# A change to a kernel

A Trainium2 kernel in raw Bass. Each change is traced through the code before it is run; then its result is given, and at the end why.

## The inputs

From the reference program:

~~~python
D_MODEL = 1024
BATCH = 1
SEQ = 512
DEPTH = 4
DEC_BATCH = 8
DEC_SEQ = 4
PAST_LEN = 256
PAGE_SIZE = 128
N_MIXERS = 3
N_HG_LAYERS = (DEPTH + 2) // 3
N_AT_LAYERS = (DEPTH + 1) // 3
N_RW_LAYERS = DEPTH // 3
HG_HEADS = 8
HG_DK = 128
HG_DV = D_MODEL // HG_HEADS
HG_FDIM = HG_HEADS * HG_DK
HG_CHUNK = 64
HG_F_MIN = 1e-30
AT_HEADS = 8
AT_HD = D_MODEL // AT_HEADS // 2
AT_QBLK = 128
SUBLN_EPS = 1e-5
RW_HEAD = 64
RW_HEADS = D_MODEL // RW_HEAD
RW_DECAY_LORA = 64
RW_AAA_LORA = 64
RW_GATE_LORA = 128
RW_GN_EPS = 64e-5
D_FF = 256 * ((8 * D_MODEL + 3 * 256 - 1) // (3 * 256))
RMS_EPS = 1e-6
kernel_name = 'hybrid_hgrn2_diffattn_rwkv7_decode_step'
~~~

The reference program's inputs, by name, type and shape:

~~~text
x_prompt: float32 [1, 512, 1024]
x_sample: float32 [8, 4, 1024]
cache_k: float32 [1, 20, 128, 8, 128]
cache_v: float32 [1, 20, 128, 8, 128]
page_table: int32 [8, 2]
state_hgrn: float32 [2, 8, 8, 128, 128]
state_rwkv: float32 [1, 8, 16, 64, 64]
state_shift: float32 [1, 8, 1024]
norm_mix: float32 [4, 1024]
norm_ffn: float32 [4, 1024]
final_norm: float32 [1024]
ffn_w_in: float32 [4, 1024, 5632]
ffn_w_out: float32 [4, 2816, 1024]
hg_w_in: float32 [2, 1024, 4096]
hg_lb_raw: float32 [4, 1024]
hg_norm: float32 [2, 1024]
hg_w_out: float32 [2, 1024, 1024]
at_w_in: float32 [1, 1024, 3072]
at_lam: float32 [1, 4, 64]
at_subln: float32 [1, 128]
at_w_out: float32 [1, 1024, 1024]
rw_mix: float32 [1, 6, 1024]
rw_w_rkv: float32 [1, 3, 1024, 1024]
rw_w0: float32 [1, 1024]
rw_w1: float32 [1, 1024, 64]
rw_w2: float32 [1, 64, 1024]
rw_a0: float32 [1, 1024]
rw_a1: float32 [1, 1024, 64]
rw_a2: float32 [1, 64, 1024]
rw_g1: float32 [1, 1024, 128]
rw_g2: float32 [1, 128, 1024]
rw_k_k: float32 [1, 1024]
rw_k_a: float32 [1, 1024]
rw_r_k: float32 [1, 16, 64]
rw_ln_w: float32 [1, 1024]
rw_ln_b: float32 [1, 1024]
rw_w_o: float32 [1, 1024, 1024]
~~~

## The kernel

This version passes the check below. Parts that the changes do not touch are left out, as marked.

~~~python
import math
from contextlib import ExitStack
import numpy as np
import concourse.bass as bass
from concourse import mybir
F32 = mybir.dt.float32
I32 = mybir.dt.int32
F32R = mybir.dt.float32r
ALU = mybir.AluOpType
ACT = mybir.ActivationFunctionType
AX = mybir.AxisListType
D = 1024
P = 128
KC = D // P
# ... lines 15 to 17 left out
NT = NP_TOK + NS_TOK
HALF = NT // 2
# ... lines 20 to 26 left out
HEADS = 8
# ... lines 28 to 34 left out
F_MIN = 1e-30
# ... lines 36 to 44 left out
V_MIX, V_FFN, V_FIN, V_HG, V_RWMIX = 0, 4, 8, 9, 11
# ... lines 46 to 61 left out
def constants():
# ... lines 63 to 91 left out
        both = np.where(key < PAST, past, np.where(own, -(tt - new % TB).astype(np.float64), NEG))
# ... lines 93 to 96 left out
    put("signs", np.concatenate([part == 0, part == 1], 1))
# ... lines 98 to 106 left out
    put("low", s > u)
# ... lines 108 to 111 left out
    up, low, inc = same & (sb_ < sa), same & (sb_ > sa), same & (sb_ <= sa)
    masks32 = np.zeros((P, 5 * NS_TOK))
    for i0 in (0, HD):
        masks32[i0:i0 + NS_TOK] = np.stack([up, low, up, inc, inc], 1).reshape(NS_TOK, -1)
# ... lines 116 to 143 left out
    for layer in range(depth):
# ... lines 145 to 151 left out
def build(nc, T, depth=DEPTH):
    UB = unit_bases(depth)
    with ExitStack() as ctx:
        def sb(name, shape, dt=F32):
            return ctx.enter_context(nc.sbuf_tensor(name, shape, dt))
        S = Semaphores(nc, ctx)
# ... lines 158 to 161 left out
        O = sb("o", [P, KC * NT])
# ... lines 163 to 169 left out
        scratch = sb("scratch", [P, 4])
# ... lines 171 to 177 left out
        PS = ctx.enter_context(nc.psum_tensor("ps", [P, 8, 512], F32))
        x3 = X[:, :].rearrange("p (c t) -> p c t", c=KC)
        h3 = H[:, :].rearrange("p (c t) -> p c t", c=KC)
        o3 = O[:, :].rearrange("p (c t) -> p c t", c=KC)
        vec3 = vec[:, :].rearrange("p (v c) -> p v c", v=NV)
        def const(name, rows=P):
            o, w = CO[name]
            return consts[0:rows, o:o + w]
        def slot(k, c):
            return ring[:, k * SLOT + c * P:k * SLOT + (c + 1) * P]
        def acc(k):
            return PS[:, 2 * k:2 * k + 2, 0:HALF]
# ... lines 190 to 196 left out
        hh, hl = (ar.take(KC * NT) for _ in range(2))
# ... lines 198 to 210 left out
        nm_acc = ar.take(NT)
        nm_sq = [ar.take(NT) for _ in range(2)]
        ar = Arena(arena_t, ARENA)
        ar.take(shared)
        hg_sgp, hg_sgn, hg_qs, hg_qr = (ar.take(NT) for _ in range(4))
        hg_v, hg_gs = ar.take(NT + NS_TOK), ar.take(NT)
        hg_f, hg_q, hg_qp, hg_ks = (ar.take(w) for w in (NT, NT, NT, NT + NS_TOK))
# ... lines 218 to 242 left out
        def at_const(name):
            o, w = CO[name]
            return at_c[:, o - NCONST:o - NCONST + w]
# ... lines 246 to 248 left out
        c_slope, c_gain, c_sign, c_nlam = cell[:, 10:11], cell[:, 11:12], cell[:, 12:13], cell[:, 13:14]
# ... lines 250 to 297 left out
        norms = []
        for layer in range(depth):
            norms += [f"n{layer}m"] + [f"n{layer}o"] * (layer % 3 == 0) + [f"n{layer}f"]
        norms += ["nfin"]
        def norm_name(layer, which):
            return f"n{layer}{which}"
        def nth(name):
            return norms.index(name)
# ... lines 306 to 312 stand in the diff
            if which == "f":
                return "ff_x", 2 * KC * layer + KC + CREDITS["ff_x"]
            if layer % 3 == 0:
                return "hg_x", KC * (layer // 3) + CREDITS["hg_x"]
            if layer == LAYER_AT:
                return "at_x", CREDITS["at_x"]
            return "rw_x", CREDITS["rw_x"]
        @block.sync
        def _(sp):
# ... lines 322 to 333 left out
            def units(src, width, ubase, off, count, first=False):
# ... lines 335 to 341 left out
                if first:
                    for k in range(2, SLOTS):
                        load(0, k, False)
                with sp.Fori(1 if first else 0, count // 4) as i:
# ... lines 346 to 349 left out
            def attention_units(layer):
# ... lines 351 to 369 left out
                sp.wait_ge(S("norm_rms"), nth(norm_name(layer, "m")) + 1)
# ... lines 371 to 427 left out
        def _(pe):
            def unit(k, a, rhs, blocks=KC, start=True, stop=True):
                for c in range(blocks):
                    for hf in range(2):
                        mm = pe.matmul(PS[:, 2 * a + hf, 0:HALF], slot(k, c), rhs(c, hf),
                                       start=start and c == 0, stop=stop and c == blocks - 1)
                return mm
            def from_h(c, hf):
                return h3[:, c, hf * HALF:(hf + 1) * HALF]
# ... lines 437 to 447 stand in the diff
                    for hf in range(2):
                        o = c * NT + hf * HALF
                        mm = pe.matmul(PS[:, 2 * a + hf, 0:HALF], part[:, ws], rhs[:, o:o + HALF],
                                       start=start and n == 0, stop=stop and n == 2)
                return mm
            def feed_forward(layer):
                name = norm_name(layer, "f")
# ... lines 455 to 462 left out
                for s in range(2):
                    unit0, block0 = 2 * HU * layer + HU * s, FC * layer + FU * s
                    def up(i, par, begin=False):
# ... lines 466 to 470 left out
                        for g in range(2):
                            pe.wait_ge(S("ff_wl"), i * 4 + (unit0 + 2 * par + g + 1))
                            if begin and not s and par and g:
                                pe.wait_ge(S("norm_rms"), nth(name) + 1)
                            first = begin and not s and par == 0
                            product(2 * par + g, g, ff_hh, ff_hl, KC, "ff_hl" if first and not g else None, KC * layer)
                            if first and g:
                                norm(name, 3)
# ... lines 479 to 490 left out
            def hgrn(layer):
# ... lines 492 to 494 left out
                def project(h, first, last, head0=False):
                    for n in range(first, last):
# ... lines 497 to 500 left out
                        if head0 and k == 0:
                            pe.wait_ge(S(L + "hl"), 2 * KC * j + c + 1)
                        mm = block_product(k % 2, k % 2, c, hh, hl, c == 0, c == KC - 1)
# ... lines 504 to 515 left out
                def mix(h, more):
# ... lines 517 to 523 left out
                    pe.wait_ge(S(L + "state"), h + 1)
                    for c in range(NCH):
                        pe.transpose(PS[:, 6, c * P:(c + 1) * P], hg_v[:, c * P:(c + 1) * P], const("ident"))
                    pe.transpose(PS[0:2 * NS_TOK, 7, 0:P], hg_v[:, NP_TOK:NT + NS_TOK], const("ident")).then_inc(S(L + "vt_mm"), 1)
                    ahead(3)
                    pe.wait_ge(S(L + "vt_ev"), h + 1)
                    for n in range(LEVELS):
                        if n:
                            ahead(3 if n in (1, 4) else 2)
                        pe.wait_ge(S(L + "lvl"), h * (LEVELS + 1) + n + 1)
                        q = hg_q if n == 0 else hg_qp
                        for c in range(NCH):
                            mm = level_products(n, 4 + n % 2, c, hg_ks[:, c * P:(c + 1) * P], q[:, c * P:(c + 1) * P])
                        if n <= 2:
                            mm = pe.matmul(PS[0:NS_TOK, 7 - n % 2, 0:NS_TOK], hg_ks[:, NP_TOK:NT],
# ... lines 539 to 547 left out
                    pe.wait_ge(S(L + "lvl"), (h + 1) * (LEVELS + 1))
                    for c in range(NCH):
                        pe.transpose(PS[:, 6, c * P:(c + 1) * P], hg_ks[:, c * P:(c + 1) * P], const("ident"))
                    pe.transpose(PS[0:2 * NS_TOK, 7, 0:P], hg_ks[:, NP_TOK:NT + NS_TOK], const("ident")).then_inc(S(L + "kt_mm"), 1)
# ... lines 552 to 566 left out
                    for b in range(NB):
                        rows = slice(b % 4 * NS_TOK, (b % 4 + 1) * NS_TOK)
                        pe.matmul(PS[rows, 5, P:2 * P], hg_qx[:, b * NS_TOK:(b + 1) * NS_TOK], hg_s0[:, b * P:(b + 1) * P],
                                  start=b < 4, stop=b > 4, skip_group_check=True)
                    pe.matmul(PS[0:NS_TOK, 5, P:2 * P], hg_ats[0:NS_TOK, :], hg_vts[0:NS_TOK, :], start=False, stop=True,
                              skip_group_check=True).then_inc(S(L + "smp_mm"), 1)
# ... lines 573 to 578 left out
                    pe.matmul(PS[:, 5, 0:NS_TOK], hg_os, const("stack"), start=True, stop=True).then_inc(S(L + "o_mm"), 1)
                    ahead(6)
                def out_block(m, c):
# ... lines 582 to 584 left out
                    if m == 0:
                        pe.wait_ge(S(L + "hl"), 2 * KC * j + KC + c + 1)
                    mm = block_product(m % 4, m % 2, c, hh, hl, c == 0, c == KC - 1)
# ... lines 588 to 590 left out
                if layer == 0:
                    pe.wait_ge(S("consts_in"), 16 * NCONST_LOADS)
                norm(norm_name(layer, "m"), 2)
                project(j * HEADS, KC, 4 * KC)
                pe.wait_ge(S("norm_rms"), nth(norm_name(layer, "m")) + 1)
# ... lines 596 to 608 stand in the diff
                for m in range(KC):
                    if m >= len(accs):
                        pe.wait_ge(S(L + "x"), h * KC + (m - len(accs) + 1) + 1)
                    if m == 0:
                        loaded((base + d) % 4, h, base + d)
                    for hf in range(2):
                        mm = pe.matmul(PS[:, 2 * accs[m % len(accs)] + hf, 0:HALF], slot((base + d) % 4, m),
                                       rhs[:, hf * HALF:(hf + 1) * HALF], start=True, stop=True)
                    mm.then_inc(S(L + "out_mm") if m < KC - 1 else S("unit_done"), 1)
            def attention(layer):
                ident = const("ident")
                def keys(h, first, last, x_in=False):
                    for c in range(first, last):
# ... lines 622 to 627 left out
                        mm = block_product(1, 0, c, hh, hl, c == 0, c == KC - 1)
                    if last == KC:
                        mm.then_inc(S("unit_done"), 1)
                def queries(h, first, last, head0=False):
                    for c in range(first, last):
# ... lines 633 to 636 left out
                        mm = block_product(0, 1, c, hh, hl, c == 0, c == KC - 1)
                    if last == KC:
                        mm.then_inc(S("unit_done"), 1)
                def values(h, first, last, more):
                    for c in range(first, last):
# ... lines 642 to 644 left out
                        mm = block_product(0, 2, c, hh, hl, c == 0, c == KC - 1)
                    if last == KC:
                        mm.then_inc(S("unit_done"), 2 if more else 1)
                def out_block(m, c):
# ... lines 649 to 657 left out
                    mm = block_product(m % 4, m % 2, c, hh, hl, c == 0, c == KC - 1)
                    if c == KC - 1:
                        mm.then_inc(S("unit_done"), 1)
                def mix(h, more):
# ... lines 662 to 753 left out
                    for half in range(2):
                        hs = slice(half * P, (half + 1) * P)
                        pe.matmul(PS[:, 6, hs], at_atn[0:NS_TOK, hs], at_vts[0:NS_TOK, :], start=True, stop=False,
                                  skip_group_check=True)
                        for pg in range(PAGES):
                            for g in range(4):
                                o, k0 = (half * PAGES + pg) * 16 + g * TB, ((4 * half + g) * PAGES + pg) * P
                                mm = pe.matmul(PS[NS_TOK * g:NS_TOK * g + TB, 6, hs], at_att[:, o:o + TB], at_vc[:, k0:k0 + P],
                                               start=False, stop=pg == PAGES - 1, skip_group_check=True)
# ... lines 763 to 772 left out
                norm(norm_name(layer, "m"), 2)
# ... lines 774 to 782 left out
            def rwkv(layer):
                base = UB[layer, "mix"]
                ident, blocks = const("ident"), const("blocks")
                norm(norm_name(layer, "m"), 0)
                def unit_block(n, c):
# ... lines 788 to 794 left out
                    mm = block_product(n % 2, n % 2, c, hh, hl, c == 0, c == KC - 1)
# ... lines 796 to 802 left out
                def over_tokens(a, w, src):
                    for hf in range(2):
                        mm = pe.matmul(PS[:, 2 * a + hf, 0:HALF], w, src[:, hf * HALF:(hf + 1) * HALF], start=True, stop=True)
                    return mm
                def by_chunk(bank, a, b, one_group=False, n0=0):
                    for n in range(n0, N2):
                        cs = slice(n * C2, (n + 1) * C2)
                        for hd in rw_heads:
                            mm = pe.matmul(PS[hd, bank, cs], a[hd, cs], b[hd, cs], start=n == 0 or not one_group,
                                           stop=not one_group, skip_group_check=one_group)
                    return mm
                def by_chunk_more(bank, a, b, stop=False):
                    for n in range(N2):
                        cs = slice(n * C2, (n + 1) * C2)
                        for hd in rw_heads:
                            mm = pe.matmul(PS[hd, bank, cs], a[hd, cs], b[hd, cs], start=False, stop=stop, skip_group_check=True)
                    return mm
                def hidden_wa():
                    pe.wait_ge(S("rw_xm"), KC + 2)
                    pe.wait_ge(S("rw_lw_in"), 16)
                    for c in range(KC):
                        for hf in range(2):
# ... lines 825 to 926 left out
                def sample_u(h):
                    s = h % 2
                    pe.wait_ge(S(f"rw_s0_in{s}"), 16 * (h // 2 + 1))
                    for rows, hd in zip(rw_rows, rw_heads):
                        pe.matmul(PS[hd, 7, 0:NS_TOK], rw_hvs[s][rows, :], rw_xts[s][rows, :], start=True, stop=False,
                                  skip_group_check=True)
# ... lines 933 to 979 left out
                def pair(h):
# ... lines 981 to 1039 left out
                    for c in range(1, N2):
# ... lines 1041 to 1048 left out
                        for hd in rw_heads:
                            pe.matmul(PS[hd, 4, cs], st[hd, :], r[hd, cs], start=False, stop=True, skip_group_check=True)
# ... lines 1051 to 1061 left out
                def out_block(m, c):
# ... lines 1063 to 1071 left out
                    mm = block_product((0, 3, 1, 2)[m % 4], m % 2, c, hh, hl, c == 0, c == KC - 1)
# ... lines 1073 to 1108 left out
            for last in range(2):
                if last:
                    pe.wait_ge(S("norm_sq"), KC * nth("nfin") + KC)
                else:
                    pe.wait_ge(S("norm_acc"), sums("nfin") + KC - 2)
                src = nm_sq[(KC - 1) % 2] if last else nm_acc
                for q in range(4):
                    mm = pe.matmul(PS[q * 32:(q + 1) * 32, 0, 0:NT // 4], const("ones")[:, 0:32], src[:, q * (NT // 4):(q + 1) * (NT // 4)],
                                   start=not last, stop=bool(last), skip_group_check=True)
            mm.then_inc(S("norm_ssq"), 1)
            pe.wait_ge(S("fin_r"), 1)
            for q in range(4):
                rows = slice(q * 32, (q + 1) * 32)
                mm = pe.matmul(PS[:, 4 + q, 0:NT // 4], const("ones")[rows, :], rstd[rows, 0:NT // 4], start=True, stop=True)
            mm.then_inc(S("fin_mm"), 1)
        @block.scalar
        def _(act):
            def square(name, src, c):
                if c > 2:
                    act.wait_ge(S("norm_acc"), sums(name) + c - 2)
                act.activation(nm_sq[c % 2] if c else nm_acc, src[:, c, :], ACT.Square).then_inc(S("norm_sq"), 1)
            def root(name, a):
                act.wait_ge(S("norm_ssq"), nth(name) + 1)
                act.activation(halves(rstd[:, :]), acc(a), ACT.Sqrt, scale=1.0 / D, bias=scratch[:, 0:1])\
                   .then_inc(S("norm_rms"), 1)
            def high(L, gain, src, dst, c):
                act.activation(dst[:, c * NT:(c + 1) * NT], src[:, c, :], ACT.Copy, scale=vec3[:, gain, c:c + 1])\
                   .then_inc(S(L + "hh"), 1)
# ... lines 1137 to 1161 left out
            def after_feed_forward(layer, c):
                x_sem, x0 = x_ready(layer, "f")
                act.wait_ge(S(x_sem), x0 + c + 1)
                if layer + 1 < depth and (layer + 1) % 3 == 0:
                    high("hg_", V_MIX + layer + 1, x3, hh, c)
                    if c >= KC - 2:
                        hg_split(layer + 1, (layer + 1) // 3 * HEADS, c - (KC - 2))
                if layer + 1 == LAYER_AT:
                    high("at_", V_MIX + layer + 1, x3, hh, c)
# ... lines 1171 to 1174 left out
                square(norm_name(layer + 1, "m") if layer + 1 < depth else "nfin", x3, c)
            def feed_forward(layer):
                base = UB[layer, "ff"]
                for s in range(2):
                    block0 = FC * layer + FU * s
                    def up(i, par, width, begin=False):
                        n = HU * s + 2 * par
                        first = begin and not s and par == 0
                        done(base, i, n)
                        ff_split(layer, i, n + 2, width)
                        if first:
                            done(base, i, n + 1)
                            ff_split(layer, i, n + 3, width)
                            root(norm_name(layer, "f"), 3)
                        act.wait_ge(S("ff_g"), i * 2 + (par + 1 + block0))
                        act.activation(ff_gate[par], ff_gate[par], ACT.Silu).then_inc(S("ff_silu"), 1)
                        if not first:
# ... lines 1192 to 1208 left out
            def hgrn(layer):
# ... lines 1210 to 1212 left out
                name_o = norm_name(layer, "o")
                def raw(h, k, first=False):
                    done(base, h, k)
                    hg_split(layer, h, k + 2)
                    if first and k == 0:
                        root(norm_name(layer, "m"), 2)
                    if k == 0:
                        act.wait_ge(S(L + "dr_f"), h + 1)
                        act.activation(hg_sgn, hg_sgp, ACT.Sigmoid, scale=-1.0)
                        act.activation(hg_sgp, hg_sgp, ACT.Sigmoid).then_inc(S(L + "ev_f"), 1)
                    if k == 1:
                        act.wait_ge(S(L + "dr_q"), h + 1)
                        act.activation(hg_qs, hg_qr, ACT.Sigmoid).then_inc(S(L + "ev_q"), 1)
# ... lines 1226 to 1228 left out
                def mix(h, more):
# ... lines 1230 to 1235 left out
                    else:
                        for c in range(KC - 1):
                            high(L, V_HG + j, o3, hh, c)
                    act.wait_ge(S(L + "lvl"), h * (LEVELS + 1) + SMALL + 2)
# ... lines 1240 to 1250 left out
                    if not more:
                        high(L, V_HG + j, o3, hh, KC - 1)
                    act.wait_ge(S("norm_acc"), h + (sums(name_o) - j * HEADS))
                    act.activation(nm_sq[0], O[:, bass.ds((h - j * HEADS) * NT, NT)], ACT.Square).then_inc(S("norm_sq"), 1)
# ... lines 1255 to 1260 left out
                mix((j + 1) * HEADS - 1, False)
                for m in range(KC):
                    act.wait_ge(S("unit_done"), UB[layer, "out"] + m + 1)
                    if m < KC - 2:
                        hg_split(layer, (j + 1) * HEADS, m + 2)
# ... lines 1266 to 1272 stand in the diff
                base = UB[layer, "mix"]
                act.wait_ge(S("col_dve"), 2)
                act.activation(c_lam[:, 2:4], c_lam[:, 0:2], ACT.Exp).then_inc(S("col_act"), 1)
                root(norm_name(layer, "m"), 2)
                at_split(layer, 0, 2)
# ... lines 1278 to 1282 left out
                def out_high(c):
                    act.activation(hh[:, c * NT:(c + 1) * NT], o3[:, c, :], ACT.Copy).then_inc(S("at_hh"), 1)
# ... lines 1285 to 1355 left out
                for m in range(KC):
# ... lines 1357 to 1362 left out
                    square(norm_name(layer, "f"), x3, m)
            def rwkv(layer):
                base = UB[layer, "mix"]
                root(norm_name(layer, "m"), 0)
                def high_part(src, c):
                    act.activation(hh[:, c * NT:(c + 1) * NT], of_pair(src, c), ACT.Copy).then_inc(S("rw_hh"), 1)
# ... lines 1369 to 1442 left out
                def pair(h):
                    s, n, g = h % 2, h + 1, h - 1
                    more, former = n < HEADS, g >= 0
                    def state(c):
# ... lines 1447 to 1479 left out
                    state(0)
# ... lines 1481 to 1483 left out
                    state(1)
                    if more:
                        matrix(n)
                    for c in range(2, 6):
                        state(c)
                    sample_u(h)
                    state(6)
                    state(7)
# ... lines 1492 to 1508 left out
                act.activation(halves(rw_hwa[0:HD, :]), PS[0:HD, 4:6, 0:HALF], ACT.Tanh).then_inc(S("rw_hidden"), 1)
                act.activation(halves(rw_hwa[HD:P, :]), PS[HD:P, 4:6, 0:HALF], ACT.Copy).then_inc(S("rw_hidden"), 1)
# ... lines 1511 to 1548 left out
                for m in range(KC):
# ... lines 1550 to 1555 left out
                    square(norm_name(layer, "f"), x3, m)
            for c in range(KC):
# ... lines 1558 to 1561 left out
                high("hg_", V_MIX, x3, hh, c)
# ... lines 1563 to 1568 left out
            act.wait_ge(S("norm_ssq"), nth("nfin") + 1)
            act.activation(rstd[:, 0:NT // 4], PS[:, 0, 0:NT // 4], ACT.Sqrt, scale=1024.0 / D, bias=scratch[:, 1:2])\
               .then_inc(S("norm_rms"), 1)
        @block.vector
        def _(dve):
            def factor(name):
                dve.wait_ge(S("norm_rms"), nth(name) + 1)
                dve.reciprocal(rstd[:, :], rstd[:, :])
                dve.drain()
            def add_squares(name, c):
                if c:
                    dve.wait_ge(S("norm_sq"), KC * nth(name) + c + 1)
                    dve.drain()
                    dve.tensor_tensor(nm_acc, nm_acc, nm_sq[c % 2], ALU.add).then_inc(S("norm_acc"), 1)
            def low(L, count, gain, src, hi, lo, c):
                cs = slice(c * NT, (c + 1) * NT)
                dve.wait_ge(S(L + "hh"), count + c + 1)
                dve.scalar_tensor_tensor(lo[:, cs], src[:, c, :], vec3[:, gain, c:c + 1], hi[:, cs].bitcast(F32),
                                         ALU.mult, ALU.subtract).then_inc(S(L + "hl"), 1)
# ... lines 1588 to 1607 left out
            def after_mixer(layer, c):
                low("ff_", KC * layer, V_FFN + layer, x3, ff_hh, ff_hl, c)
                add_squares(norm_name(layer, "f"), c)
            def after_feed_forward(layer, c):
                if layer + 1 < depth and (layer + 1) % 3 == 0:
                    j = (layer + 1) // 3
                    low("hg_", 2 * KC * j, V_MIX + layer + 1, x3, hh, hl, c)
                    if c >= KC - 2:
                        hg_rest(layer + 1, j * HEADS, c - (KC - 2))
                if layer + 1 == LAYER_AT:
                    low("at_", 0, V_MIX + layer + 1, x3, hh, hl, c)
# ... lines 1619 to 1622 left out
                if layer + 1 < depth:
                    add_squares(norm_name(layer + 1, "m"), c)
                else:
                    if c == 0:
                        dve.memset(scratch[:, 1:2], 1024.0 * RMS_EPS)
                    if c < KC - 1:
                        add_squares("nfin", c)
            def feed_forward(layer):
                base = UB[layer, "ff"]
                for s in range(2):
                    block0 = FC * layer + FU * s
                    def up(i, par, width, begin=False):
                        n = HU * s + 2 * par
                        first = begin and not s and par == 0
                        if first:
                            ff_rest(layer, i, n + 2, width)
                            ff_rest(layer, i, n + 3, width)
                            factor(norm_name(layer, "f"))
# ... lines 1641 to 1643 left out
                        if not first:
# ... lines 1645 to 1647 left out
                        if not first:
# ... lines 1649 to 1663 left out
                    for m in range(KC):
                        dve.wait_ge(S("unit_done"), base + n0 + m + 1)
                        xm = halves(X[:, m * NT:(m + 1) * NT])
                        dve.tensor_tensor(xm, xm, acc(2 + m % 2), ALU.add).then_inc(S("ff_x"), 1)
# ... lines 1668 to 1671 left out
            def hgrn(layer):
                L = "hg_"
                j = layer // 3
                name_o = norm_name(layer, "o")
                base = UB[layer, "mix"] - 4 * HEADS * j
                def evict(h, k):
                    dst, drained = ((hg_sgp, "dr_f"), (hg_qr, "dr_q"), (hg_v[:, 0:NT], "dr_v"), (hg_gs, "dr_g"))[k]
# ... lines 1679 to 1681 left out
                    if k == 2:
                        last = dve.tensor_tensor(hg_v[:, NT:NT + NS_TOK], PS[:, 1, HALF - NS_TOK:HALF], rstd[:, NP_TOK:NT], ALU.mult)
# ... lines 1684 to 1690 left out
                dve.tensor_scalar(oml, lb, -1.0, 1.0, ALU.mult, ALU.add)
                hg_rest(layer, j * HEADS, 2)
                factor(norm_name(layer, "m"))
                dve.memset(nm_acc, 0.0)
                for k in range(4):
                    evict(j * HEADS, k)
                    if k < 2:
                        hg_rest(layer, j * HEADS, k + 3)
                def mix(h, more):
                    dve.tensor_copy(scratch[:, 1:2], lbt[:, bass.ds(h - j * HEADS, 1)])
                    dve.tensor_copy(scratch[:, 3:4], lbs[:, bass.ds(h + (layer - j) * KC, 1)])
# ... lines 1702 to 1712 stand in the diff
                        hg_vts[0:2 * NS_TOK, :].unsqueeze(1).to_broadcast([2 * NS_TOK, NB // 2, P]),
                        const("bmask", 2 * NS_TOK)[:, 0:NB // 2].unsqueeze(2).to_broadcast([2 * NS_TOK, NB // 2, P]),
                        ALU.mult).then_inc(S(L + "vx"), 1)
                    dprev, doff = hg_f, 0
                    for n in range(LEVELS):
                        dve.drain()
                        dve.wait_ge(S(L + "lvl_mm"), h * LEVELS + n + 1)
                        if n == 0:
                            dve.tensor_tensor(hg_qp, hg_q, hg_f, ALU.mult).then_inc(S(L + "lvl"), 1)
                        else:
# ... lines 1723 to 1726 left out
                            kv = hg_ks[:, 0:size].rearrange("p (m a b) -> p m a b", a=2, b=blk)
# ... lines 1728 to 1733 left out
                            dve.tensor_tensor(kv[:, :, 0, :], kv[:, :, 0, :],
                                              dv[:, :, 1:2].to_broadcast([P, m, blk]), ALU.mult).then_inc(S(L + "lvl"), 1)
                            if n == 2:
                                ds_ = dn[:, NP_TOK // 4:NT // 4]
                            if n == 3:
                                dve.tensor_copy(hg_ks[:, NT:NT + NS_TOK], hg_ks[:, NP_TOK:NT])
# ... lines 1740 to 1762 left out
                        if not more and n < KC - 1:
                            low(L, 2 * KC * j + KC, V_HG + j, o3, hh, hl, n)
# ... lines 1765 to 1767 left out
                    for c in range(1, NCH):
                        dve.drain()
                        st = dve.scalar_tensor_tensor(hg_s[:, c * P:(c + 1) * P], hg_s[:, (c - 1) * P:c * P],
                                                      dprev[:, c:c + 1], PS[:, 5, c * P:(c + 1) * P], ALU.mult, ALU.add)
                    st.then_inc(S(L + "s"), 1)
                    if more:
                        evict(h + 1, 2)
                    dve.wait_ge(S(L + "ev_g"), h + 1)
                    dve.wait_ge(S(L + "o_mm"), h + 1)
# ... lines 1777 to 1782 stand in the diff
                                                      PS[:, 6 + b // 4, (b % 4) * P:(b % 4 + 1) * P], ALU.mult, ALU.add)
# ... lines 1784 to 1794 stand in the diff
                dve.wait_ge(S(L + "st_free"), HEADS * (j + 1) + 1)
                for m in range(KC):
                    if m < KC - 2:
                        hg_rest(layer, (j + 1) * HEADS, m + 2)
                    else:
                        ff_rest(layer, 0, m - (KC - 2), D)
# ... lines 1801 to 1803 left out
                    dve.tensor_tensor(halves(hg_f), acc(m % 4), halves(rstd[:, :]), ALU.mult)
                    dve.drain()
                    xm = X[:, m * NT:(m + 1) * NT]
                    dve.tensor_tensor(xm, xm, hg_f, ALU.add).then_inc(S(L + "x"), 1)
                    after_mixer(layer, m)
            def add_rows(L, h, base, d, accs, layer=None):
                if layer is not None:
                    ff_rest(layer, 0, 0, D)
                for m in range(KC):
# ... lines 1813 to 1817 left out
                    dve.tensor_tensor(xm, xm, acc(accs[m % len(accs)]), ALU.add).then_inc(S(L + "x"), 1)
                    if layer is not None and m:
                        low("ff_", KC * layer, V_FFN + layer, x3, ff_hh, ff_hl, m - 1)
                if layer is not None:
                    low("ff_", KC * layer, V_FFN + layer, x3, ff_hh, ff_hl, KC - 1)
                    ff_rest(layer, 0, 1, D)
                    for c in range(KC):
                        add_squares(norm_name(layer, "f"), c)
            def attention(layer):
# ... lines 1827 to 1832 left out
                dve.reduce_sum(c_lam[:, 1:2], lv[:, 2, :], AX.X).then_inc(S("col_dve"), 1)
                dve.memset(c_sub, SUBLN_EPS)
                dve.memset(at_qx, 0.0)
                dve.tensor_scalar(c_gain, subln[:, :], 1.0 - LAM_INIT, None, ALU.mult)
                dve.wait_ge(S("col_act"), 2)
                dve.tensor_tensor(c_nlam, c_lam[:, 3:4], c_lam[:, 2:3], ALU.subtract)
# ... lines 1839 to 1847 stand in the diff
                def key_evict(h, first=False):
                    dve.wait_ge(S("unit_done"), h * 4 + (base + 1))
                    if not first:
                        dve.wait_ge(S("at_kv_free"), h)
                    dve.tensor_tensor(halves(at_k), acc(1), halves(rstd[:, :]), ALU.mult).then_inc(S("at_ev_k"), 1)
# ... lines 1853 to 1861 left out
                def mix(h, more):
                    def biased(n):
# ... lines 1864 to 1866 left out
                        dve.scalar_tensor_tensor(sb_, dist[:, NP_TOK - keys:].unsqueeze(1).to_broadcast([P, 2, keys]), c_slope,
                                                 PS[:, 4:6, 0:keys], ALU.mult, ALU.add).then_inc(S("at_scored"), 1)
# ... lines 1869 to 1872 left out
                    def mixed(n):
# ... lines 1874 to 1878 left out
                        dve.tensor_tensor(c_rl[par][:, 1:2], c_rl[par][:, 1:2], c_nlam, ALU.mult)
                        dve.tensor_scalar(p0, p0, c_rl[par][:, 0:1], None, ALU.mult)
                        dve.drain()
                        dve.scalar_tensor_tensor(p0, p1, c_rl[par][:, 1:2], p0, ALU.mult, ALU.add).then_inc(S("at_mixed"), 1)
# ... lines 1883 to 1887 left out
                    def out_low(c):
                        cs = slice(c * NT, (c + 1) * NT)
                        dve.wait_ge(S("at_hh"), KC + c + 1)
                        dve.tensor_tensor(hl[:, cs], O[:, cs], hh[:, cs].bitcast(F32), ALU.subtract).then_inc(S("at_hl"), 1)
# ... lines 1892 to 1915 left out
                    dve.scalar_tensor_tensor(ss, at_const("bs").rearrange("p (c k) -> p c k", c=2), c_slope, PS[:, 4:6, 0:KEYS],
                                             ALU.mult, ALU.add).then_inc(S("at_scored"), 1)
# ... lines 1918 to 1929 left out
                    dve.tensor_scalar(c_sco, c_srl, c_sign, None, ALU.mult)
                    dve.drain()
                    for half in range(2):
                        last = dve.tensor_scalar(at_selc[:, half * P:(half + 1) * P], at_const("sel"), c_sco[:, half:half + 1], None,
# ... lines 1934 to 1947 left out
                    else:
                        out_low(KC - 1)
                        for m in range(KC):
                            if m < KC - 2:
                                out_rest(m + 2)
                            else:
                                ff_rest(layer, 0, m - (KC - 2), D)
                            dve.wait_ge(S("unit_done"), UB[layer, "out"] + m + 1)
                            xm = halves(X[:, m * NT:(m + 1) * NT])
                            dve.tensor_tensor(xm, xm, acc(m % 4), ALU.add).then_inc(S("at_x"), 1)
# ... lines 1958 to 1963 stand in the diff
                dve.wait_ge(S("at_kv_free"), HEADS)
            def rwkv(layer):
                base = UB[layer, "mix"]
                def chunks(ap, n, c):
                    return ap.rearrange("p (n c) -> p n c", c=c)
# ... lines 1969 to 1972 left out
                def lvl(n, upper, rows=slice(0, P), w=C2):
# ... lines 1974 to 1977 left out
                def mixed(mix, dst, c):
                    return dve.scalar_tensor_tensor(of_pair(dst, c), o3[:, c, :], vec3[:, V_RWMIX + mix, c:c + 1], h3[:, c, :],
                                                    ALU.mult, ALU.add)
                def low_part(src, k, c):
                    cs = slice(c * NT, (c + 1) * NT)
                    dve.wait_ge(S("rw_hh"), KC * k + c + 1)
                    dve.tensor_tensor(hl[:, cs], of_pair(src, c), hh[:, cs].bitcast(F32), ALU.subtract).then_inc(S("rw_hl"), 1)
# ... lines 1985 to 1992 left out
                def decays(n):
                    s = n % 2
                    dve.wait_ge(S("rw_prep_ev"), upto(PREP_EV, "w", n))
                    dve.tensor_tensor_scan(rw_bc[s], const("reset"), rw_p[s], 0.0, ALU.mult, ALU.add)
                    dve.drain()
                    dve.tensor_tensor(rw_pp[s], rw_bc[s], rw_p[s], ALU.subtract).then_inc(S("rw_prep"), 1)
                def rates(n):
# ... lines 2000 to 2002 left out
                    dve.tensor_scalar(rw_k2[s], rw_be[s], -1.0, gain(V_KA, n), ALU.add, ALU.mult)
                    dve.tensor_tensor(rw_kn[s], rw_kn[s], rw_rn[s], ALU.mult)
                    dve.drain()
                    dve.scalar_tensor_tensor(rw_k2[s], rw_k2[s], 1.0, k, ALU.add, ALU.mult)
# ... lines 2007 to 2035 left out
                def first_level(n):
                    s = n % 2
                    eye = every(const("eye64"))
                    dve.wait_ge(S("rw_mat_mm"), upto(MAT, "m", n))
                    dve.tensor_tensor(mat(rw_x[s]), mat(PS[:, 1, :]), every(lvl(0, 0)), ALU.mult).then_inc(S("rw_masked"), 1)
                    dve.wait_ge(S("rw_mt_ev"), n + 1)
                    dve.tensor_tensor(mat(rw_xt[s]), mat(rw_mt[s]), every(lvl(0, 1)), ALU.mult)
# ... lines 2043 to 2045 left out
                def level_mask(h, lv):
                    return dve.tensor_tensor(mat(rw_ml[h % 2]), mat(rw_mt[h % 2]), every(lvl(lv, 1)), ALU.mult)
                def masked(n, step, dst, bank, mask):
                    dve.wait_ge(S("rw_mat_mm"), upto(MAT, step, n))
                    dve.tensor_tensor(mat(dst), mat(PS[:, bank, :]), every(const(mask)), ALU.mult).then_inc(S("rw_masked"), 1)
# ... lines 2051 to 2056 left out
                def sample_first_level(h):
# ... lines 2058 to 2060 left out
                    eye = const("eye64")[rows, 0:NS_TOK]
                    dve.drain()
                    dve.tensor_tensor(rw_xs[s][rows, :], ms, lvl(0, 0, rows, NS_TOK), ALU.mult)
                    dve.tensor_tensor(rw_xts[s][rows, :], mts, lvl(0, 1, rows, NS_TOK), ALU.mult)
                    dve.tensor_tensor(rw_mls[s][rows, :], mts, lvl(1, 1, rows, NS_TOK), ALU.mult)
# ... lines 2066 to 2074 left out
                def spread(dst, src):
                    rows = slice(0, HD + NS_TOK)
                    return dve.tensor_tensor(dst[rows, :].rearrange("p (b v) -> p b v", b=NB),
                                             src[rows, :].unsqueeze(1).to_broadcast([HD + NS_TOK, NB, HD]),
                                             const("bmask")[rows, :].unsqueeze(2).to_broadcast([HD + NS_TOK, NB, HD]), ALU.mult)
                def sample_state(h):
# ... lines 2081 to 2085 left out
                    dve.tensor_tensor(rw_st0[s], rw_st0[s], PS[:, 5, :], ALU.add).then_inc(S("rw_state"), 1)
                def centred(g):
                    o = halves(of_pair(rw_R, g))
                    dve.wait_ge(S("rw_gn_mm"), upto(GN_MM, "mu", g))
                    dve.scalar_tensor_tensor(o, acc(1), -1.0 / HD, o, ALU.mult, ALU.add).then_inc(S("rw_oc"), 1)
# ... lines 2091 to 2096 left out
                def gated(g):
                    o = of_pair(rw_R, g)
                    dve.drain()
                    dve.scalar_tensor_tensor(o, o, gain(V_LNB, g), of_pair(rw_K, g), ALU.add, ALU.add)
# ... lines 2101 to 2103 left out
                def pair(h):
# ... lines 2105 to 2141 left out
                    eye, pc = every(const("eye64")), chunk_ends(h)[0]
# ... lines 2143 to 2175 left out
                factor(norm_name(layer, "m"))
# ... lines 2177 to 2259 left out
                for m in range(KC):
# ... lines 2261 to 2266 left out
                    dve.tensor_tensor(xm, xm, acc((0, 3, 1, 2)[m % 4]), ALU.add).then_inc(S("rw_x"), 1)
# ... lines 2268 to 2308 left out
            dve.wait_ge(S("norm_rms"), nth("nfin") + 1)
# ... lines 2310 to 2315 left out
        def _(pool):
# ... lines 2317 to 2320 left out
            def hgrn(layer):
                L = "hg_"
                j = layer // 3
                with pool.Fori(j * HEADS, (j + 1) * HEADS) as h:
                    pool.dma_start(hg_s0, T["hg_s0"][bass.ds(h, 1), :, :].rearrange("a p n -> (a p) n"))\
                        .then_inc(S(L + "s0_in"), 16)
                    pool.wait_ge(S(L + "state"), h + 1 + 1)
# ... lines 2328 to 2336 left out
            def attention(layer):
                pool.dma_start(at_c, T["consts"][:, NCONST:NCONST + NAT_CONST]).then_inc(S("at_c_in"), 16)
# ... lines 2339 to 2393 left out
            for layer in range(depth):
                if layer == 1:
                    pool.wait_ge(S("ff_x"), 2 * KC * layer + CREDITS["ff_x"])
                    pool.wait_ge(S("norm_rms"), nth(norm_name(layer, "m")) + 1)
# ... lines 2398 to 2421 left out
    for layer in range(depth):
# ... lines 2423 to 2481 left out
~~~

## The check

Each version is built for the chip and then run in the instruction-level simulator with its race detector on. The run must end, and the outputs must be finite and agree with the reference within bounds. A version can fail by a data race, a semaphore race, a deadlock, NaN or inf, wrong values, a read of memory that it has not written, or a refusal by the build. The simulator fills memory that was never written with NaN and refuses most reads of bytes that still belong to an earlier tile.

## Change 1, to the kernel above

~~~diff
--- before.py
+++ after.py
@@ -306,7 +306,7 @@
         def plain(name):
             return name in ("n2m", "nfin")
         def sums(name):
-            return sum(KC if n.endswith("o") else KC - 1 for n in norms[:nth(name)])
+            return sum(KC - 1 for n in norms[:nth(name)])
         def nth_plain(name):
             return [n for n in norms if plain(n)].index(name)
         def x_ready(layer, which):
@@ -437,11 +437,16 @@
             def loaded(k, i, ubase):
                 pe.wait_ge(S(f"slot_in{k}"), i * 16 + 16 * (ubase // 4 + 1))
             def norm(name, a):
-                pe.wait_ge(S("norm_acc"), sums(name) + (KC if name.endswith("o") else KC - 1))
+                pe.wait_ge(S("norm_acc"), sums(name) + KC - 1)
                 for hf in range(2):
                     mm = pe.matmul(PS[:, 2 * a + hf, 0:HALF], const("ones"), nm_acc[:, hf * HALF:(hf + 1) * HALF],
                                    start=True, stop=True)
                 mm.then_inc(S("norm_ssq"), 1)
+            def norm_part(squares, a, first):
+                for hf in range(2):
+                    mm = pe.matmul(PS[:, 2 * a + hf, 0:HALF], const("ones"), squares[:, hf * HALF:(hf + 1) * HALF],
+                                   start=first, stop=not first, skip_group_check=True)
+                return mm
             def block_product(a, w, c, hi, lo, start, stop):
                 ws = slice(c * P, (c + 1) * P)
                 for n, (part, rhs) in enumerate(((wh3[w], hi), (wh3[w], lo), (wl3[w], hi))):
@@ -596,13 +601,18 @@
                 with pe.Fori(j * HEADS, (j + 1) * HEADS - 1) as h:
                     mix(h, True)
                 mix((j + 1) * HEADS - 1, False)
+                name_o = norm_name(layer, "o")
+                pe.wait_ge(S("norm_acc"), sums(name_o) + KC - 1)
+                norm_part(nm_acc, 2, True)
                 out_block(0, KC - 1)
+                pe.wait_ge(S("norm_sq"), KC * nth(name_o) + KC)
+                norm_part(nm_sq[0], 2, False).then_inc(S("norm_ssq"), 1)
                 out_block(1, KC - 1)
-                pe.wait_ge(S(L + "state"), HEADS * (j + 1) + 1)
-                norm(norm_name(layer, "o"), 3)
                 for m in range(2, KC):
+                    if m == 2:
+                        pe.wait_ge(S("norm_rms"), nth(name_o) + 1)
                     if m == 3:
-                        pe.wait_ge(S("norm_rms"), nth(norm_name(layer, "o")) + 1)
+                        pe.wait_ge(S(L + "state"), HEADS * (j + 1) + 1)
                     for c in range(KC):
                         out_block(m, c)
             def out_rows(L, h, base, rhs, d, accs):
@@ -1266,7 +1276,7 @@
                     else:
                         ff_split(layer, 0, m - (KC - 2), D)
                     if m == 0:
-                        root(name_o, 3)
+                        root(name_o, 2)
                     after_mixer(layer, m)
                     square(norm_name(layer, "f"), x3, m)
             def attention(layer):
@@ -1702,11 +1712,11 @@
                     dve.drain()
                     dve.wait_ge(S(L + "ev_f"), h + 1)
                     dve.wait_ge(S(L + "ev_q"), h + 1)
+                    dve.tensor_scalar(hg_ks[:, 0:NT], hg_sgn, scratch[:, 1:2], None, ALU.mult)
+                    dve.tensor_tensor(hg_q, hg_qs, hg_qr, ALU.mult).then_inc(S(L + "lvl"), 1)
                     dve.tensor_scalar(hg_f, hg_sgp, scratch[:, 1:2], scratch[:, 3:4], ALU.mult, ALU.add)
-                    dve.tensor_scalar(hg_ks[:, 0:NT], hg_sgn, scratch[:, 1:2], None, ALU.mult)
-                    dve.tensor_tensor(hg_q, hg_qs, hg_qr, ALU.mult)
-                    dve.drain()
-                    dve.tensor_scalar(hg_f, hg_f, F_MIN, None, ALU.max).then_inc(S(L + "lvl"), 1)
+                    dve.drain()
+                    dve.tensor_scalar(hg_f, hg_f, F_MIN, None, ALU.max)
                     dve.wait_ge(S(L + "vt_ev"), h + 1)
                     dve.tensor_tensor(
                         hg_vx[0:2 * NS_TOK, :].rearrange("p (b v) -> p b v", b=NB // 2),
@@ -1777,6 +1787,8 @@
                     dve.tensor_tensor(O[:, bass.ds((h - j * HEADS) * NT, NP_TOK)], PS[:, 4, :], hg_gs[:, 0:NP_TOK], ALU.mult)
                     dve.tensor_tensor(O[:, bass.ds((h - j * HEADS) * NT + NP_TOK, NS_TOK)], PS[:, 5, 0:NS_TOK],
                                       hg_gs[:, NP_TOK:NT], ALU.mult).then_inc(S(L + "out"), 1)
+                    if not more:
+                        low(L, 2 * KC * j + KC, V_HG + j, o3, hh, hl, KC - 1)
                     for b in range(NB):
                         bs = slice(b * P, (b + 1) * P)
                         st = dve.scalar_tensor_tensor(hg_s0[:, bs], hg_s0[:, bs], ds_[:, b:b + 1],
@@ -1784,11 +1796,9 @@
                     st.then_inc(S(L + "state"), 1)
                     if more:
                         hg_rest(layer, h + 1, 4)
+                        dve.wait_ge(S("norm_sq"), h + (KC * nth(name_o) - j * HEADS + 1))
+                        dve.tensor_tensor(nm_acc, nm_acc, nm_sq[0], ALU.add).then_inc(S("norm_acc"), 1)
                         evict(h + 1, 3)
-                    else:
-                        low(L, 2 * KC * j + KC, V_HG + j, o3, hh, hl, KC - 1)
-                    dve.wait_ge(S("norm_sq"), h + (KC * nth(name_o) - j * HEADS + 1))
-                    dve.tensor_tensor(nm_acc, nm_acc, nm_sq[0], ALU.add).then_inc(S("norm_acc"), 1)
                 with dve.Fori(j * HEADS, (j + 1) * HEADS - 1) as h:
                     mix(h, True)
                 mix((j + 1) * HEADS - 1, False)
@@ -1839,9 +1849,6 @@
                 dve.drain()
                 dve.tensor_scalar(c_nlam, c_nlam, -LAM_INIT, None, ALU.add)
                 dve.drain()
-                dve.wait_ge(S("at_c_in"), 16)
-                signs = at_const("signs")
-                dve.scalar_tensor_tensor(c_sign, signs[:, 1:2], c_nlam, signs[:, 0:1], ALU.mult, ALU.add)
                 factor(norm_name(layer, "m"))
                 at_rest(layer, 0, 2)
                 dist = const("dist")
@@ -1958,6 +1965,9 @@
                             after_mixer(layer, m)
                 key_evict(0, True)
                 query_evict(0)
+                dve.wait_ge(S("at_c_in"), 16)
+                signs = at_const("signs")
+                dve.scalar_tensor_tensor(c_sign, signs[:, 1:2], c_nlam, signs[:, 0:1], ALU.mult, ALU.add)
                 with dve.Fori(0, HEADS - 1) as h:
                     mix(h, True)
                 mix(HEADS - 1, False)
~~~

### Trace

1. The hunks, in order.
- `sums`: each norm now counts KC-1 = 7 increments of `norm_acc`; "o" norms counted 8.
- PE `norm`: same constant. New `norm_part(squares, a, first)` writes `PS[:, 2*a+hf, 0:HALF]` as half of an accumulation.
- PE end of `hgrn`: waits `norm_acc`, `norm_part(nm_acc, 2, True)`, `out_block(0, KC-1)`, waits `norm_sq`, `norm_part(nm_sq[0], 2, False)` with `norm_ssq`. The `norm_rms` wait goes to m == 2, the `state` wait to m == 3. Banks 4 and 5 replace 6 and 7.
- ACT: `root(name_o, 2)`.
- DVE start of `mix`: `hg_ks` and `hg_q` come first, with `lvl` on the `hg_q` product; the F_MIN clamp carries no increment.
- DVE after the `O` writes: last head's `low(..., KC-1)` goes before the state loop.
- DVE end of `mix`: the `nm_acc` add only for `more`, before `evict(h + 1, 3)`.
- Attention: the `at_c_in` wait and `c_sign` go below the first evictions.

2. Do the `norm_acc` counts agree? For layer 0, `n0m` gives 7 (`add_squares` acts only for c = 1..7), so sums("n0o") = 7. The Fori over heads 0..6 adds once each: 8..14. The last head adds nothing. PE waits 7 + 7 = 14, reachable. ACT at head h waits `h + sums`: 7 at head 0, 10 at head 3, 14 at head 7; all supplied by the previous head's add. sums("n0f") = 14, and its `square` for c = 3 waits 15, the add for c = 1. `norm_sq` still gets 8 per norm: nth("n0o") = 1, so PE waits 16, which is the last head's square. For layer 3 the `j * HEADS` term cancels in the same way. The counts close.

3. Is `nm_acc` or `nm_sq[0]` overwritten while PE reads it? The next writer is ACT's `square(norm_name(layer, "f"), x3, 0)`, issued after `root(name_o, 2)`, which waits `norm_ssq`. That increment is on the second `norm_part`, the last of both readers on PE; the Trainium skill states that matmuls complete in program order. No conflict.

4. Is the sum formed correctly? First part `start=True`, second `start=False`, into banks 4 and 5. Between them stands `out_block(0, KC-1)` into acc 0, banks 0 and 1, so it cannot clear their written bits. The zero region covers the bank in all quadrants. Arithmetic closes, provided nobody else is using those banks.

5. Who else uses banks 4 and 5 then? For the last head, h = 7, PE in `mix` ends with `pe.matmul(PS[:, 5, 0:NS_TOK], hg_os, ...).then_inc(S(L + "o_mm"), 1)` and `ahead(6)`. DVE waits `dve.wait_ge(S(L + "o_mm"), h + 1)` and only then reads `PS[:, 4, :]` and `PS[:, 5, 0:NS_TOK]` into `O`, with `out` incremented. So these reads follow PE's last matmul of the mix. PE next runs `ahead(6)`, then the new wait `sums(name_o) + KC - 1` = 14, then `norm_part(nm_acc, 2, True)`, which writes columns 0:HALF of banks 4 and 5 in all 128 partitions.

6. Does the `norm_acc` wait order that write behind the reads? Value 14 is the add of head 6, which DVE issues inside the Fori, before `mix` of head 7 begins. It says nothing about head 7's `O` products. The semaphore that would tell is `out`, and PE does not wait on it here.

7. Does `ahead(6)` give the order indirectly? Its body is left out. The printed `out_block` for m == 0 waits `hl` at `2 * KC * j + KC + c + 1`. For m = 0 and m = 1 the blocks left for after the mix are `out_block(0, KC-1)` and `out_block(1, KC-1)`, so the blocks taken ahead have c at most 6. Their lows come from `if not more and n < KC - 1: low(..., n)` in DVE code above the `o_mm` wait, so they are satisfied before the `O` reads. Only c = 7 needs the low that stands after the `O` writes, and `out_block(0, KC-1)` now comes after the first `norm_part`. Weight splits by DVE past this point are only `if more`, so they give no edge for the last head either.

8. How did the old order hold? `out_block(0, KC-1)` waited for the last `hl`, hence for `O`, and then a `state` wait covered banks 6 and 7. The new first part stands ahead of both. PE writes banks 4 and 5 while DVE may still be reading them: unordered write and read of the same bytes. The Trainium skill also calls a TensorE write and a VectorE read of one bank and quadrant at once a `PSUM_COLLISION`. The second `norm_part` is safe: it waits the last square, which reads `O`.

9. m == 2 and m == 3: `out_block(2, ...)` writes acc 2, after `norm_rms`, so after `root` has read it. `out_block(3, ...)` writes banks 6 and 7 after `state` at `HEADS * (j + 1) + 1`, the last state loop. Both close.

10. DVE start: PE's level 0 reads `hg_ks` and `hg_q` after `lvl`. `hg_ks` is written just before the incrementing product; the Trainium skill says VectorE's queue is strict FIFO and the next operation starts once the pipe is empty, so the increment covers it. `hg_f` is read next at n == 0 by DVE, after `dve.drain()`. The clamp follows its own drain. `lvl` still gets LEVELS + 1 per head.

11. The early `low(KC-1)` waits `hh`, which ACT's `high(..., o3, hh, KC - 1)` raises. ACT's wait for `O` is in left-out lines. It needs `O`, written already; a dependency of that `high` on `state` is not printed.

12. DVE's earlier `norm_sq` wait precedes `evict(h + 1, 3)`. If ACT took the gate of h + 1 before the square there would be a cycle; that call is in left-out lines, so nothing is concluded.

13. `c_sign`: `c_nlam` is drained, `at_c_in` is waited before the read, and its use at `c_sco` lies inside the `mix` calls below. It closes.

14. Weighing: step 8 is an absent edge on every run, whatever the timing; step 12 is only a possibility on unseen lines. The forecast is a data race in PSUM banks 4 and 5, between `norm_part(nm_acc, 2, True)` and the last head's reads into `O`.

Verdict before the run: it fails with a data race (chance of passing: 10 in 100).

### Result

The version failed with a data race.

~~~text
PsumBankConflict: PSUM bank conflict (core 0): DVE READ(ps) and the earlier PE WRITE(ps) both use PSUM bank 4, partitions 0-31, and nothing orders them: the earlier instruction is PE instruction #2775 and engine DVE is only synchronized with PE instructions through #2774.
Prior Instruction I-2590 :  PE Matmult wait:S[norm_acc]>=14 out=[dt.float32@ps_set+2048:[[4096, 128], [1, 272]]] in=[dt.float32@arena_set+26304:[[29104, 128], [1, 272]], dt.float32@consts_set+128:[[2672, 128], [1, 128]]] start_tensor_calc=True stop_tensor_calc=False tile_size=(128, 128) tile_position=(0, 0) 
Current Instruction I-20715 : DVE TensorTensor wait:S[hg_o_mm]>=8 out=[dt.float32@o_set+3808:[[4352, 128], [1, 512]]] in=[dt.float32@ps_set+2048:[[4096, 128], [1, 512]], dt.float32@arena_set+17088:[[29104, 128], [1, 512]]] op=AluOpType.mult 
~~~

## Trying a fix

Steps 5 to 8 found it: I-2590 is `norm_part(nm_acc, 2, True)`, waiting only for `norm_acc` 14; I-20715 is the last head's `PS[:, 4, :]` read, behind `hg_o_mm` 8. The first part needs an edge from those reads; `out_block(0, KC - 1)`, through `hl`, supplies it.

~~~diff
--- before.py
+++ after.py
@@ -603,7 +603,7 @@
                 mix((j + 1) * HEADS - 1, False)
                 name_o = norm_name(layer, "o")
+                out_block(0, KC - 1)
                 pe.wait_ge(S("norm_acc"), sums(name_o) + KC - 1)
                 norm_part(nm_acc, 2, True)
-                out_block(0, KC - 1)
                 pe.wait_ge(S("norm_sq"), KC * nth(name_o) + KC)
                 norm_part(nm_sq[0], 2, False).then_inc(S("norm_ssq"), 1)
~~~

`out_block(0, KC - 1)` waits for the last `hl`, which DVE raises after both `O` products, so banks 4 and 5 are free when the first part starts. No count changes, and the two parts stay split around the `norm_sq` wait. DVE reached head 7, so the moved `evict` did not deadlock heads 0 to 6. The remaining risk is a later fault, such as the left-out wait ahead of the last `high`. Chance of passing: 85 in 100.

The patched version passed the check.

The pass bears out the cause: the race is gone and no later fault shows. The patch cures the fault by printed order, since the last `hl` is raised after both `O` products; no chip ran it. It gives up the first part's place ahead of `out_block(0, KC - 1)`, so that block no longer stands between the two parts. The change's other hunks stay, tested only together.

## Why change 1 failed

The deciding rule, from the PSUM page of the skill and the message, is that two engines on one bank and quadrant must be ordered. Before the change the last `hl` gave that order, and the norm used banks 6 and 7 behind a `state` wait. A run on a chip could go wrong: a collision, or the last head's HGRN output overwritten before it is read (not run).

The trace in hindsight. The forecast before the run was right, and steps 5 to 8 decided it.

Step 2 is false in "all supplied by the previous head's add": head 0 has no previous head, and its 7 comes from the adds of the norm before, `n0m`. The counts still close.

Step 7 is false in "are only `if more`": DVE also calls `hg_rest(layer, (j + 1) * HEADS, m + 2)` after the last mix, but for units 2 to 7, so the missing edge stands.

Step 10 is false in "the next operation starts once the pipe is empty": the VectorE page says an operation that is not held starts earlier, and that DRAIN is no data-visibility fence. The patched version keeps that increment, and the check reports no race on it.

Steps 11 and 12 rested on left-out lines. The patched version keeps both orders and ends, so neither deadlocks in the simulator.

To carry over. When a matmul is moved earlier or to other PSUM banks, find the last access to those banks and quadrants by another engine, read or write. Check that some wait ahead of the matmul, directly or through other engines, counts an increment raised by that access or ordered after it; an increment from a loop trip before that access does not give that order.
